# A change to a kernel

A Trainium2 kernel in Tile. Each change is traced through the code before it is run; then its result is given, and at the end why.

## The inputs

From the reference program:

~~~python
D_MODEL = 1024
BATCH = 1
SEQ = 1024
DEPTH = 2
GRID_W = 64
CTX_LEN = 256
N_MIXERS = 2
N_HEADS = 16
N_KV_HEADS = 4
HEAD_DIM = D_MODEL // N_HEADS
GQA_GROUP = N_HEADS // N_KV_HEADS
Q_DIM = N_HEADS * HEAD_DIM
KV_DIM = N_KV_HEADS * HEAD_DIM
ROPE_AXIS_DIM = HEAD_DIM // 2
ROPE_THETA = 10000.0
ATTN_SCALE = HEAD_DIM ** -0.5
Q_BLOCK = 128
FOURIER_GROUPS = 4
N_GROUPS = 4
EXPERTS_PER_GROUP = 8
N_EXPERTS = N_GROUPS * EXPERTS_PER_GROUP
TOP_K_IN_GROUP = 2
D_EXPERT = D_MODEL // 2
MOE_BLOCK = 128
N_ATTN_LAYERS = (DEPTH + N_MIXERS - 1) // N_MIXERS
N_FOURIER_LAYERS = DEPTH // N_MIXERS
EPS = 1e-6
kernel_name = 'hybrid_attn_fourier_hmoe_dit'
_drawn_inputs = setup_inputs
def setup_inputs(seed: int = 0) -> dict:
    key = jax.random.key(seed)
    ks = jax.random.split(key, 21)
    nrm = lambda k, shape, s: jax.random.normal(k, shape, jnp.float32) * s
    return {
        'x': nrm(ks[0], (BATCH, SEQ, D_MODEL), 1.0),
        'c': nrm(ks[1], (BATCH, D_MODEL), 1.0),
        'ctx': nrm(ks[2], (BATCH, CTX_LEN, D_MODEL), 1.0),
        'c_ctx': nrm(ks[3], (D_MODEL,), 1.0),
        'w_mod': nrm(ks[4], (DEPTH, D_MODEL, 6 * D_MODEL), 0.5 * D_MODEL ** -0.5),
        'b_mod': nrm(ks[5], (DEPTH, 6 * D_MODEL), 0.02),
        'norm_mix': 1.0 + nrm(ks[6], (DEPTH, D_MODEL), 0.02),
        'norm_ffn': 1.0 + nrm(ks[7], (DEPTH, D_MODEL), 0.02),
        'attn_w_qkv': nrm(ks[8], (N_ATTN_LAYERS, D_MODEL, Q_DIM + 2 * KV_DIM), D_MODEL ** -0.5),
        'attn_q_norm': 1.0 + nrm(ks[9], (N_ATTN_LAYERS, HEAD_DIM), 0.02),
        'attn_k_norm': 1.0 + nrm(ks[10], (N_ATTN_LAYERS, HEAD_DIM), 0.02),
        'attn_w_o': nrm(ks[11], (N_ATTN_LAYERS, Q_DIM, D_MODEL), Q_DIM ** -0.5),
        'fourier_w_o': nrm(ks[12], (N_FOURIER_LAYERS, D_MODEL, D_MODEL), D_MODEL ** -0.5),
        'moe_w_rg': nrm(ks[13], (DEPTH, D_MODEL, N_GROUPS), D_MODEL ** -0.5),
        'moe_b_rg': nrm(ks[14], (DEPTH, N_GROUPS), 0.01),
        'moe_w_re': nrm(ks[15], (DEPTH, D_MODEL, N_EXPERTS), D_MODEL ** -0.5),
        'moe_b_re': nrm(ks[16], (DEPTH, N_EXPERTS), 0.01),
        'moe_w1': nrm(ks[17], (DEPTH, N_EXPERTS, D_MODEL, D_EXPERT), D_MODEL ** -0.5),
        'moe_w3': nrm(ks[18], (DEPTH, N_EXPERTS, D_MODEL, D_EXPERT), D_MODEL ** -0.5),
        'moe_w2': nrm(ks[19], (DEPTH, N_EXPERTS, D_EXPERT, D_MODEL), D_EXPERT ** -0.5),
        'final_norm': 1.0 + nrm(ks[20], (D_MODEL,), 0.02),
    }
def setup_inputs(seed=0):
    import zlib
    import numpy as np
    out = dict(_drawn_inputs(seed))
    spreads = {}
    factors = {'ctx': 5.332,
     'norm_mix': 7.958,
     'norm_ffn': 3.563,
     'attn_q_norm': 8.0,
     'attn_k_norm': 8.0,
     'moe_b_rg': 6.341,
     'moe_b_re': 6.064,
     'final_norm': 2.953}
    for name, (base, spread) in spreads.items():
        noise = np.random.default_rng([zlib.crc32(name.encode()), seed]).standard_normal(out[name].shape)
        drawn = base * np.exp(spread * noise) if base else spread * noise
        out[name] = __import__('jax').numpy.asarray(drawn.astype(out[name].dtype))
    for name, factor in factors.items():
        out[name] = (out[name] * factor).astype(out[name].dtype)
    return out
~~~

## The kernel

This version passes the check below. Parts that the changes do not touch are left out, as marked.

~~~python
import math
from contextlib import ExitStack, contextmanager, nullcontext
import numpy as np
import concourse.bass as bass
import concourse.tile as tile
from concourse import mybir
from concourse.masks import make_identity
from concourse._compat import with_exitstack
F32 = mybir.dt.float32
F32R = mybir.dt.float32r
BF = mybir.dt.bfloat16
I32 = mybir.dt.int32
AF = mybir.ActivationFunctionType
OP = mybir.AluOpType
# ... lines 15 to 17 left out
P = 128
D = 1024
# ... lines 20 to 31 left out
DE = 512
EPS = 1e-6
CAP = 104
# ... lines 35 to 64 left out
    r = []
    for _ in range(2):
        b = v.astype(np.float32).view(np.uint32).astype(np.uint64)
        b = (b + 0x7FF + ((b >> 12) & 1)) & 0xFFFFF000
        r.append(b.astype(np.uint32).view(np.float32))
        v = v - r[-1]
    return r
def host_tables():
    f = np.float32
    half = 16
    inv = (f(10000.0) ** (-np.arange(half, dtype=f) / f(half))).astype(f)
    t = token_order()
    ar = (t // 64).astype(f)[:, None] * inv
    ac = (t % 64).astype(f)[:, None] * inv
    rc = np.concatenate([np.cos(ar), np.cos(ar), np.cos(ac), np.cos(ac)], 1).astype(f)
    rs = np.concatenate([-np.sin(ar), np.sin(ar), -np.sin(ac), np.sin(ac)], 1).astype(f)
    n = np.arange(512)
    ang = 2.0 * np.pi * ((n[:, None] * n[None, :]) % 1024) / 1024.0
    pc, ps = np.cos(ang) / 512.0, np.sin(ang) / 512.0
    sgn = 1.0 - 2.0 * (n % 2)
    c0 = ((sgn - 1.0) / 512.0)[None]
    m = np.arange(P)
    an2 = 2.0 * np.pi * ((m[:, None] * (m[None, :] + 1)) % 256) / 256.0
    cc, cs = np.cos(an2), np.sin(an2)
    cc[:, 127] *= 0.5
    ce = np.zeros((36, 4, P))
    ci = np.zeros((36, 4))
    ca = np.zeros((P, 4, 4))
    for i in range(4):
        ce[i, i] = ce[32 + i, i] = -sgn[:P] * np.where(m == 127, 0.5, 1.0)
        ci[i, i] = ci[32 + i, i] = 1.0
        ca[:, i, i] = 1.0
    alt = np.zeros((P, 2))
    alt[:, 0] = -sgn[:P] / 512.0
    r = {"rope_c": rc, "rope_s": rs, "dft_c0": c0, "dft_ce": ce, "dft_ci": ci, "dft_ca": ca, "dft_alt": alt,
         "dft_msk": (m[:, None] > 0)}
    r["dft_pc"] = pc
    for k, v in (("ps", ps), ("cc", cc), ("cs", cs)):
        r[f"dft_{k}h"], r[f"dft_{k}l"] = two_parts(v)
    return {k: v.astype(f) for k, v in r.items()}
class Ctx:
    def pool(self, st, name, bufs, side=None, psum=False):
        kw = {"space": PSUM} if psum else {}
        if side:
            kw["side"] = side
        return st.enter_context(self.tc.tile_pool(name=name, bufs=bufs, reuse_waits="tile", **kw))
@contextmanager
def behind(g, ins, engine=mybir.EngineType.SP):
    cur = g.nc.cur_bb.bb.instructions
    last = cur[-1]
    yield
    for i in cur[next(k for k in range(len(cur) - 1, -1, -1) if cur[k] is last) + 1:]:
        if i.engine == engine:
            g.tc.add_manual_dep(i, ins.name, mybir.DependencyInfo(mybir.DependencyClass.Sync, mybir.DependencyReason.DATA),
                                reason="behind")
def rsqrt(g, pool, dst, src, scale, shape, tag, pw=False):
    nc = g.nc
    v, a = (pool.tile([P] + shape[1:], F32, name=tag + x)[:shape[0]] for x in "va")
    nc.vector.tensor_scalar(v, src, scale, EPS, OP.mult, OP.add)
    if pw:
        g.pow = nc.gpsimd.tensor_tensor(dst, v, g.mhalf.to_broadcast(shape), OP.pow).ins
    else:
        nc.scalar.activation(a, v, AF.Sqrt)
        nc.vector.reciprocal(dst, a)
# ... lines 129 to 135 stand in the diff
class Place:
    def __init__(self, get, rows=False):
        self.get, self.rows = get, rows
    def tile(self, shape, dt, name):
        return self.get()
def set_raws(g, more=()):
    g.raws = list(more) + [g.raw] * 2
def load_piece(g, src, k, eng=None, order="(k p) n -> p k n"):
    t = raw_tile(g)
    eng = eng or g.nc.sync
    src = src.rearrange(order, p=P)
    ts = t if isinstance(t, list) else [t]
    k //= len(ts)
    for i, v in enumerate(ts):
        g.piece = eng.dma_start(v.rearrange("p (k n) -> p k n", k=k), src[:, k * i:k * i + k]).ins
    return t
def split_piece(g, t, hp, dst=None, lo_eng=None):
    nc = g.nc
    if dst is None:
        h, l = hp.tile([P, 2048], F32R, name="wh"), hp.tile([P, 2048], F32R, name="wl")
    else:
        h, l = dst[:, 0], dst[:, 1]
    nc.scalar.copy(h, t)
    (lo_eng or nc.vector).tensor_sub(l, t, h)
    return h, l
def mm3(nc, out, lh, ll, wh, wl, start, stop):
    nc.tensor.matmul(out, lh, wh, start=start, stop=False)
    nc.tensor.matmul(out, lh, wl, start=False, stop=False)
    nc.tensor.matmul(out, ll, wh, start=False, stop=stop)
def adaln_setup(g):
    nc = g.nc
    with g.tc.tile_pool(name="ada0", bufs=1) as p, g.tc.tile_pool(name="ada0p", bufs=1, space=PSUM) as pp:
        c16 = p.tile([16, P], F32, name="c16")
        nc.sync.dma_start(c16[0:8], g.a["c"].rearrange("o (k p) -> (o k) p", p=P))
        nc.sync.dma_start(c16[8:16], g.a["c_ctx"].rearrange("(k p) -> k p", p=P))
        pt = pp.tile([P, 16], F32, name="pt")
        nc.tensor.transpose(pt, c16, g.ident[:16, :16])
        nc.vector.memset(g.scol, 0.0)
        nc.scalar.activation(g.scol[:, :, 0:2].rearrange("p k c -> p c k"), pt.rearrange("p (c k) -> p c k", c=2), AF.Silu)
def adaln_group(g, l, gi, pp, wk, conds=1, tag=None, after=False):
    nc = g.nc
    box = {}
    def piece(k):
        if k == 0:
            box["ps"] = pp.tile([P, 512], F32, name="adap")
            b = g.a["b_mod"][l:l + 1, 2048 * gi:2048 * gi + 2048]
            for c in range(conds):
                nc.sync.dma_start(g.bm[c:128:32], b.rearrange("o (j n) -> (o j) n", j=4))
        ps = box["ps"]
        src = g.a["w_mod"][l, k * P:(k + 1) * P, 2048 * gi:2048 * gi + 2048]
        if after and k < 3:
            with g.tc.issue_after(g.qs_load.ins):
                w = load_piece(g, src, 1)
        else:
            w = load_piece(g, src, 1)
        for j in range(4):
            nc.tensor.matmul(ps[32 * j:32 * j + 32], g.scol[:, k], w[:, 512 * j:512 * j + 512],
                             start=(k == 0), stop=(k == KD - 1))
    def fin():
        row = wk.tile([P, 512], F32, name="adar", tag=tag or "adar")
        nc.vector.tensor_add(row, box["ps"], g.bm)
        return row
    return [lambda k=k: piece(k) for k in range(KD)] + [fin]
def adaln_store(g, l, gi, row):
    g.nc.sync.dma_start(g.mod[l][0:1, 2048 * gi:2048 * gi + 2048].rearrange("o (j n) -> (o j) n", j=4), row[0:128:32])
def bcast_row(g, dst, src_row, eng=None):
    n = src_row.shape[1]
    (eng or g.nc.gpsimd).dma_start(dst, bass.AP(tensor=src_row.tensor, offset=src_row.offset, ap=[[0, P], [1, n]]))
def load_x(g, dst, t, eng=None):
    nc = g.nc
    if t < 4:
        (eng or nc.sync).dma_start(dst, g.a["x"][0, t * P:(t + 1) * P])
    else:
        nc.gpsimd.indirect_dma_start(out=dst, out_offset=None, in_=g.a["x"].rearrange("b s d -> (b s) d"),
                                     in_offset=bass.IndirectOffsetOnAxis(ap=g.rev[:, t - 4:t - 3], axis=0))
def row_stats(g, pool, x, dst, tag, junk=None, n=P, pw=False):
# ... lines 212 to 215 left out
    g.act = nc.scalar.activation(junk, x, AF.Square, accum_out=ss).ins
    rsqrt(g, pool, dst, ss, 1.0 / D, [n, 1], tag, pw)
def phase_qkv(g):
# ... lines 219 to 224 left out
    with ExitStack() as st:
        hp = g.pool(st, "qkw", 2)
        one = g.pool(st, "qk1", 1)
        w0 = g.Xp.tile([P, 2, 2, 2048], F32, name="X")
# ... lines 229 to 233 left out
        sub = ExitStack()
        wk = g.pool(sub, "qk", 2)
        order = list(range(NT, NTA)) + list(range(NT))
        xs = {}
        def s0(t):
# ... lines 239 to 243 left out
            rs = wk.tile([P, 1], F32, name="rs")
            row_stats(g, wk, x, rs, "st")
            nc.vector.tensor_scalar(x, x, rs, None, OP.mult)
            xs[t] = x
        nm8 = one.tile([8, P], F32, name="nm8")
# ... lines 249 to 263 left out
        gain = one.tile([P, 2, 2, HD], F32, name="gain")
        T = one.tile([P, 2, 2, NT, HD], F32, name="T")
        for b in early:
            g.raws.remove(b)
        w0 = g.Xp.tile([P, 2, 2, 2048], F32R, name="X")
# ... lines 269 to 281 left out
        modT = one.tile([P, 16, 2], F32, name="modT")
# ... lines 283 to 289 left out
        nmc = one.tile([P, KD], F32, name="nmc")
        nc.vector.tensor_copy(nmc, ptn[:, 0, :8])
        Ac = one.tile([P, 2, KD], F32, name="Ac")
        for c in range(2):
            nc.vector.scalar_tensor_tensor(Ac[:, c], modT[:, 8:16, c], 1.0, nmc, OP.add, OP.mult)
# ... lines 295 to 308 left out
        def s1(t):
            lat = t < NT
            c = 0 if lat else 1
            if t not in xs:
                s0(t)
            x = xs.pop(t)
# ... lines 315 to 333 left out
        def s2(t, W, fill):
# ... lines 335 to 338 left out
            nc.scalar.copy(g.V[:, t], kv[:, 256:512])
# ... lines 340 to 342 left out
            nc.scalar.copy(kcat[:, :, 0], kf)
            nc.scalar.copy(kcat[:, :, 1], kf)
            nc.vector.tensor_sub(kcat[:, :, 2], kf, kcat[:, :, 0])
            ks[t] = kcat
        def s3(t):
            kcat = ks.pop(t)
            def hi():
# ... lines 350 to 352 left out
                nc.scalar.copy(g.KS[:, :, t * P:(t + 1) * P], pk)
# ... lines 354 to 361 left out
        for i, t in enumerate(order):
# ... lines 363 to 368 left out
            if i == WQ_AT:
                with tc.issue_after(g.sq):
# ... lines 371 to 373 left out
        sub.close()
        wk = g.pool(st, "qk2", 2)
# ... lines 376 to 383 left out
        def q2(t, nb, fill):
# ... lines 385 to 389 left out
            with tc.issue_after(g.sq):
                finish()
            def parts():
                qcat = cat.tile([P, 8, 2, HD], F32R, name="cat")
                nc.scalar.copy(qcat[:, :, 0], qf)
                nc.vector.tensor_sub(qcat[:, :, 1], qf, qcat[:, :, 0])
                qs_[t, nb] = qcat
            todo.append(parts)
# ... lines 398 to 401 left out
        def q3(t, nb):
            qcat = qs_.pop((t, nb))
            qs = wk.tile([P, 8, P], F32R, name="qst", bufs=1)
            def part(u):
# ... lines 406 to 409 left out
                nc.scalar.copy(qs[:, hs], pq)
# ... lines 411 to 443 left out
def smax_steps(g, u, qs, wk, pp, tag, tagt, bufs=None):
# ... lines 445 to 466 left out
    def fin():
        mc = box["mc"]
        for h in range(2):
# ... lines 470 to 472 left out
            nc.scalar.copy(qm[64:66, h], pt[:2])
    todo += [negate, fin]
    return qm, todo
def norm_rope(g, wk, ps, nh, out, T, gain):
# ... lines 477 to 480 left out
    g.sq = nc.scalar.activation(sq, src, AF.Square).ins
    ss = wk.tile([P, nh], F32, name=tag + "ss")
    nc.vector.reduce_sum(ss, sq, axis=AX.X)
    rs = wk.tile([P, nh], F32, name=tag + "rs")
    rsqrt(g, wk, rs, ss, 1.0 / HD, [P, nh], tag)
    rb = rs[:, :, None].to_broadcast([P, nh, HD])
# ... lines 487 to 501 left out
def phase_attn(g):
    nc, tc, a = g.nc, g.tc, g.a
    with ExitStack() as st:
        pp = g.pool(st, "atP", 2)
        wk = g.pool(st, "at", 2)
# ... lines 507 to 522 left out
        def main(u, fill):
# ... lines 524 to 596 left out
            nc.scalar.copy(ou, po)
# ... lines 598 to 601 left out
            def total():
# ... lines 603 to 607 left out
                nc.scalar.copy(su, ps)
# ... lines 609 to 614 left out
        for l, gi in ((0, 1), (0, 2), (1, 0), (1, 1), (1, 2)):
            steps = adaln_group(g, l, gi, po_, wk, after=not ada)
# ... lines 617 to 620 left out
        for i, u in enumerate(units):
            queries(i + 2)
            f1 = smax(i + 1) if i + 1 < len(units) else []
            if i == 6:
                with tc.issue_after(g.qs_load.ins):
# ... lines 626 to 636 left out
        wl = W[k // 2][1].rearrange("p (k n) -> p k n", k=2)[:, k % 2, ns]
        mm3(nc, ps, oh[:, k], ol[:, k], wh, wl, k == 0, k == KD - 1)
def fold_steps(g, pool):
# ... lines 640 to 649 left out
    def combine(q, n):
        r = box[q, n]
        ws = [pool.tile([P, 512], F32, name=f"fs{i}") for i in range(2)]
        for w, op in zip(ws, (OP.add, OP.subtract)):
# ... lines 654 to 656 left out
    def part(q, n, i):
        w = box[q, n][i]
        h = pool.tile([P, 512], F32R, name="fh", bufs=1)
        nc.scalar.copy(h, w)
# ... lines 661 to 689 left out
def phase_wo(g):
    nc, tc, a = g.nc, g.tc, g.a
    mo = Moe(g, 0)
    mo.begin()
    with ExitStack() as st:
# ... lines 695 to 698 left out
        with ExitStack() as sw:
            wk = g.pool(sw, "wo", 2)
            one = g.pool(sw, "wo1", 1)
            hp = g.pool(sw, "wow", 2)
            pm = g.pool(sw, "wom", 2, psum=True)
            G1 = one.tile([P, D], F32, name="G1")
            bcast_row(g, G1, g.mod[0][0:1, 2 * D:3 * D], nc.sync)
            def split(t):
# ... lines 707 to 709 left out
                g.act = nc.scalar.copy(oh, o).ins
# ... lines 711 to 718 left out
            fold = fold_steps(g, g.pool(sf, "fold", 2, side="right"))
            xs = {}
            def fetch(t):
                xs[t] = wk.tile([P, D], F32, name="x")
                load_x(g, xs[t], t, nc.scalar)
# ... lines 724 to 727 left out
            for t in range(NT):
                oh, ol = O.pop(t)
                x = xs.pop(t)
# ... lines 731 to 737 left out
                def folds(p):
                    for _ in range(min(FOLDS[t][p], len(fold))):
                        with tc.issue_after(g.act):
                            fold.pop(0)()
# ... lines 742 to 780 left out
        with tc.issue_after(g.lt):
# ... lines 782 to 784 left out
def route_setup(g, mo, one, wk):
    nc, a, l = g.nc, g.a, mo.l
    r = Ctx()
    r.A2 = one.tile([P, D], F32, name="A2")
    r.B2 = one.tile([P, D], F32, name="B2")
# ... lines 790 to 794 left out
    def gain():
        nc.vector.scalar_tensor_tensor(nf, r.A2, 1.0, nf, OP.add, OP.mult)
        nc.scalar.copy(r.A2.rearrange("t (q j p) -> t q j p", q=2, j=4), nf.rearrange("t (q p j) -> t q j p", q=2, j=4))
    r.gain = gain
    r.W = one.tile([P, KD, 64], F32, name="Wr")
# ... lines 800 to 804 left out
    r.bias = one.tile([P, NG + NE], F32, name="br")
    bcast_row(g, r.bias[:, :NG], a["moe_b_rg"][l:l + 1])
    bcast_row(g, r.bias[:, NG:], a["moe_b_re"][l:l + 1])
    r.H, r.X, r.l = mo.H, mo.X, mo.l
    r.u, r.hT, r.rs, r.order, r.rsp = {}, {}, {}, [], one
# ... lines 810 to 818 left out
def route_stats(g, r, t, x1, wk, junk):
    r.rs[t] = r.rsp.tile([P, 1], F32, name=f"rs{t}")
    row_stats(g, wk, x1, r.rs[t], "rst", junk, pw=t == POW_TILE)
    g.nc.sync.dma_start(r.X[t * P:(t + 1) * P], x1)
def transposed(g, h, hT, pt_, act=False):
    nc = g.nc
    for q in range(2):
# ... lines 826 to 828 left out
        i = (nc.scalar.copy if q or act else nc.vector.tensor_copy)(hT[:, 4 * q:4 * q + 4], pt)
    g.act = i.ins
def route_transpose(g, r, t, wk, pt_):
# ... lines 832 to 837 left out
    r.h = nc.vector.scalar_tensor_tensor(u, u, r.rs[t], r.B2, OP.mult, OP.add).ins
    r.last = (nc.sync if r.l or t < NT - 1 else nc.scalar).dma_start(r.H[t * P:(t + 1) * P], u).ins
    r.order.append(t)
def logits(g, r, hT, n, wk, pt_):
# ... lines 842 to 847 left out
    g.act = g.lt = nc.scalar.copy(lt, pl).ins
# ... lines 849 to 852 left out
def route_logits(g, r, b, wk, pt_):
    p = logits(g, r, r.hT.pop(b), 2, wk, pt_)
    for i in range(2):
        g.nc.vector.scalar_tensor_tensor(g.LG[:, 2 * b + i], p[:, i], r.rs[r.order[2 * b + i]], r.bias, OP.mult, OP.add)
# ... lines 857 to 860 left out
def route_begin(g, m, l):
# ... lines 862 to 864 left out
    m.posm = m.one.tile(sh, F32, name="posm")
    m.posb = m.one.tile(sh, BF, name="posb")
    m.OHb = m.one.tile(sh, BF, name="OHb")
    m.val = m.one.tile([P, NT, NE, 5], BF, name="val")
    m.extra = m.one.tile([P, 1], I32, name="extra")
    m.te = m.one.tile([P, 2, NX], F32, name="te")
    nc.gpsimd.tensor_scalar(m.val[:, :, :, 0], g.thi[l][:, :, None].to_broadcast(sh), 1.0, None, OP.mult)
    nc.gpsimd.tensor_scalar(m.val[:, :, :, 1], g.pcol[:, None, :].to_broadcast(sh), 1.0, None, OP.mult)
def route_part(g, m, n0, n1, buf=None, pt_=None):
# ... lines 874 to 876 left out
    with ExitStack() as st:
# ... lines 878 to 880 left out
        V = nc.vector
# ... lines 882 to 908 left out
        V.scalar_tensor_tensor(les, oh1, -3.0e38, le, OP.mult, OP.add)
# ... lines 910 to 926 left out
        V.scalar_tensor_tensor(m.posm[:, ns], pre, 1.0, m.OHb[:, ns], OP.add, OP.mult)
        V.tensor_copy(m.posb[:, ns], m.posm[:, ns])
        ex = T("ex", N, NG)
        V.tensor_tensor(ex, lg[:, :, 0], gm.to_broadcast([P, N, NG]), OP.subtract)
# ... lines 931 to 938 left out
        o1, o2 = (oh.rearrange("p t g e -> p t (g e)") for oh in (oh1, oh2))
# ... lines 940 to 943 left out
        V.tensor_scalar(w1, e2, 1.0, None, OP.add)
# ... lines 945 to 950 left out
        V.tensor_mul(o1, o1, w1[:, :, None].to_broadcast(sh))
        V.tensor_mul(o2, o2, w2[:, :, None].to_broadcast(sh))
        G = o1
        V.tensor_add(G, o1, o2)
# ... lines 955 to 958 left out
        if n1 == NT:
            m.cnt = m.one.tile([P, NE], F32, name="cnt")
            V.tensor_copy(m.cnt, cnt)
def route_extra(g, m, t):
    V = g.nc.vector
# ... lines 964 to 972 left out
    for s_ in (1, 2, 4, 8, 16):
        V.tensor_copy(oth[:, :s_], cur[:, :s_])
        V.tensor_add(oth[:, s_:], cur[:, s_:], cur[:, :NE - s_])
# ... lines 976 to 983 left out
    V.tensor_scalar(m.te[:, 1], m.te[:, 1], float(CAP), float(CAP), OP.mult, OP.add)
def slot_index(g, m, wk, pp, n, posm, val, tag):
# ... lines 986 to 998 left out
    nc.vector.tensor_scalar(row, pi[:, :, 1], float(SEQ), None, OP.add)
    idx = wk.tile([CAP, n], I32, name="idx" + tag, bufs=b)
    g.idx = nc.vector.tensor_add(idx, row, pi[:, :, 0]).ins
# ... lines 1002 to 1004 left out
class Moe:
    def __init__(self, g, l):
        self.g, self.l = g, l
        self.H, self.X = g.Hs[l], g.Xs[l]
# ... lines 1009 to 1020 left out
        self.wk = self.g.pool(st, "mo", bufs)
# ... lines 1022 to 1026 left out
    def quarter(self, t, i):
# ... lines 1028 to 1030 left out
        nc.scalar.copy(h, t)
# ... lines 1032 to 1036 left out
        if pool:
            self.sub = i.ins
        else:
            self.vsub = i.ins
        return h, l
    def finish_late(self):
        for l, t, h in self.late:
            self.vsub = self.g.nc.vector.tensor_sub(l, t, h).ins
        self.late = []
        self.feed()
    def place(self, get, rows=False):
        self.g.raws.insert(0, Place(get, rows))
# ... lines 1049 to 1053 left out
    def resume(self, ins):
        self.limit = len(self.order)
        with behind(self.g, ins):
            self.feed()
    def begin_weights(self, r, last=None):
        self.limit = min(self.limit, NHELD)
        with behind(self.g, r.h) if last else self.g.tc.issue_after(r.last):
# ... lines 1061 to 1069 left out
                del self.raw[i]
            self.ns += 1
            self.feed()
    def get(self, n):
        self.split(n + AHEAD)
        return self.sp.pop(n)
    def load(self, which, e, i, eng=None):
        src = self.w[which][e]
        n = src.shape[-2] // 2
        src = src[..., i * n:(i + 1) * n, :]
        if len(src.shape) == 3:
            src = src.rearrange("o r n -> (o r) n")
        t = load_piece(self.g, src, n // P, eng, "(p k) n -> p k n")
        self.piece = self.g.piece
        return t
    def gather(self, xg, idx, src=None):
        self.last = self.g.nc.gpsimd.indirect_dma_start(out=xg, out_offset=None, in_=self.H if src is None else src,
                                            in_offset=bass.IndirectOffsetOnAxis(ap=idx, axis=0),
                                            bounds_check=SEQ - 1, oob_is_err=False)
    def xin(self, xg):
        g, nc = self.g, self.g.nc
        xh = self.wk.tile([P, KD, CAP], F32R, name="xh")
        xl = self.wk.tile([P, KD, CAP], F32R, name="xl")
        for q in range(2):
            pt = self.ps.tile([P, 4, CAP], F32, name="pt", bufs=2)
            for j in range(4):
                nc.tensor.transpose(pt[:, j], xg[:, (4 * q + j) * P:(4 * q + j + 1) * P], g.ident[:CAP, :CAP])
            nc.scalar.copy(xh[:, 4 * q:4 * q + 4], pt)
            nc.vector.tensor_sub(xl[:, 4 * q:4 * q + 4], pt, xh[:, 4 * q:4 * q + 4])
        return xh, xl
    def psum(self, name, bufs=1):
        return self.ps.tile([CAP, 512], F32, name=name, bufs=bufs)
    def mm(self, out, x, piece, i, n=0, kpp=2):
        hv, lv = (t.rearrange("p (k n) -> p k n", k=kpp)[:, :, n * 512:(n + 1) * 512] for t in piece)
        for j in range(kpp):
            k = i * kpp + j
            mm3(self.g.nc, out, x[0][:, k], x[1][:, k], hv[:, j], lv[:, j], k == 0, k == 4 * kpp - 1)
    def hidden(self, h1, h3):
        nc = self.g.nc
        s_ = self.wk.tile([CAP, DE], F32, name="s", bufs=1)
        h1, h3 = (h.rearrange("t (i p j) -> t i j p", i=2, j=2) for h in (h1, h3))
        sv = s_.rearrange("t (i j p) -> t i j p", i=2, j=2)
        nc.scalar.activation(sv, h1, AF.Silu)
        gg = self.wk.tile([P, DE], F32, name="gg", bufs=1)[:CAP]
        nc.vector.tensor_mul(gg.rearrange("t (i j p) -> t i j p", i=2, j=2), sv, h3)
        return gg
    def gT(self, gg):
        nc = self.g.nc
        pt = self.ps.tile([P, 4, CAP], F32, name="pt", bufs=2)
        for j in range(4):
            nc.tensor.transpose(pt[:, j], gg[:, j * P:(j + 1) * P], self.g.ident[:CAP, :CAP])
        gh = self.wk.tile([P, 4, CAP], F32R, name="gh")
        gl = self.wk.tile([P, 4, CAP], F32R, name="gl")
        nc.scalar.copy(gh, pt)
        nc.vector.tensor_sub(gl, pt, gh)
        return gh, gl
    def store(self, py, idx, gate):
        nc = self.g.nc
        y = self.wk.tile([CAP, D], F32, name="y")
        for n in range(2):
            ns = slice(n * 512, (n + 1) * 512)
            nc.vector.scalar_tensor_tensor(y[:, ns], py[n], gate, self.G2[:CAP, ns], OP.mult, OP.mult)
        return y, lambda: nc.gpsimd.indirect_dma_start(
            out=self.X, out_offset=bass.IndirectOffsetOnAxis(ap=idx, axis=0), in_=y, in_offset=None,
# ... lines 1134 to 1140 stand in the diff
            bcast_row(self.g, self.G2, self.g.mod[self.l][0:1, 5 * D:6 * D], self.g.nc.sync)
    def next_norm(self):
        g, nc = self.g, self.g.nc
        if self.l:
            with g.tc.issue_after(self.piece):
                bcast_row(g, self.V, g.a["final_norm"].rearrange("(o d) -> o d", o=1), nc.sync)
            return
        bcast_row(g, self.G2, g.a["norm_mix"][1:2], nc.sync)
        bcast_row(g, self.V, g.mod[1][0:1, D:2 * D], nc.sync)
        nc.vector.scalar_tensor_tensor(self.V, self.V, 1.0, self.G2, OP.add, OP.mult)
        self.tab = {}
    def table(self, n):
        with self.g.tc.issue_after(self.piece):
            self.tab[n] = dft_table(self.g, self.vec, n)
    def begin(self):
        self.st = ExitStack()
        self.m = Ctx()
        self.m.one = self.g.one
    def open_vectors(self, side=None):
        self.vst = ExitStack()
        vec = self.vec = self.g.pool(self.vst, "vec", 1, side=side)
        self.G2, self.V = (vec.tile([P, D], F32, name=n) for n in ("G2", "V"))
    def open_weights(self, side=None):
        g = self.g
        self.hp = g.pool(self.st, "mow", NSP, side=side)
        g.raws[:0] = [Place(lambda n=n: g.wowA.tile([P, 2048], F32, name=n)) for n in ("wh", "wl", "wh", "wl")]
        self.use(NRAW[self.l])
    def use(self, n):
        self.nraw += n
        self.feed()
def phase_moe(g, mo, after=None, fin=None):
    nc, tc = g.nc, g.tc
    m = mo.m
    info = {}
    with mo.st as st:
        mo.pools(st, 2)
        xgs = [mo.wk.tile([CAP, D], F32, name="xg", bufs=GA) for i in range(GA)]
        nc.gpsimd.memset(xgs[0], 0.0)
        def prep(b, n=IB):
            idx, gate = slot_index(g, m, mo.wk, mo.ps, n, lambda e: m.posb[:, :, b + e], lambda e, t: m.val[:, t, b + e], str(n))
            for e in range(n):
                info[b + e] = idx[:, e:e + 1], gate[:, e:e + 1]
        def gather(e):
            if e < NE:
                mo.gather(xgs[e % GA], info[e][0])
        prep(0, 1)
        gather(0)
        first = mo.last.ins
        with tc.issue_after(first):
            free = nc.gpsimd.memset(mo.wk.tile([P, 1], F32, name="behind", bufs=1), 0.0).ins
            for t in xgs[1:]:
                nc.gpsimd.memset(t, 0.0)
        with behind(g, free, mybir.EngineType.DVE):
            mo.finish_late()
            prep(1, 3)
        mo.resume(first)
        for e in range(1, GA):
            gather(e)
        X = {0: mo.xin(xgs[0])}
        gather(GA)
        k = 0
        prev = None
        for e in range(NE + 1):
            if e == DROP1[0]:
                mo.drop(DROP1[1][mo.l], lambda b: b.rows)
# ... lines 1206 to 1227 left out
            if late:
                late_st = mo.store(py, *info[e - 1])
                with tc.issue_after(mo.sub):
                    late_st[1]()
            if e < NE:
# ... lines 1233 to 1237 left out
                if e == 0:
                    with tc.issue_after(mo.vsub):
                        prep(IB)
                gather(e + 1 + GA)
            def third():
                nonlocal k
                h3 = mo.psum("h3")
                for i in range(4):
                    mo.mm(h3, X[e], mo.get(k + i), i)
                    if e and i == 1 and not early and not late:
                        with tc.issue_after(mo.vsub):
# ... lines 1249 to 1278 left out
            elif e:
                y, add = st_[0]
                if fin and e == NE:
                    xr = xgs[e % GA]
                    nc.vector.tensor_add(xr, xr, y)
                    fin.rows(mo.wk, xr, info[e - 1][0])
                if 1 < e < NE:
                    with tc.issue_after(mo.sub):
                        add()
                else:
                    add()
    if not fin:
        state = after()
    with ExitStack() as st:
        mo.pools(st, 1)
        wk = mo.wk
        mo.hp = g.pool(st, "mow", 2)
# ... lines 1296 to 1301 left out
        with tc.For_i(0, nx, 1):
            nc.vector.tensor_scalar(it, it, 1.0, None, OP.add)
# ... lines 1304 to 1318 left out
            nc.vector.tensor_scalar(pb, pq, ef[:, 1:2], None, OP.subtract)
# ... lines 1320 to 1345 left out
            if fin:
                mo.gather(xg, idx, mo.X)
                fin.rows(wk, xg, idx)
# ... lines 1349 to 1353 left out
def dft_table(g, pool, name, tag=None, eng=None):
# ... lines 1355 to 1358 left out
    g.table = (eng or g.nc.sync).dma_start(t.bitcast(F32), src).ins
    return t
class Fourier:
    order = [0, 4, 1, 5, 2, 6, 3, 7]
    def __init__(self, g, mo):
        nc = g.nc
        self.g = g
        self.st, self.sA, self.sC = ExitStack(), ExitStack(), ExitStack()
        fp = g.pool(self.st, "foF", 1)
        self.FE = fp.tile([68, 512], F32R, name="FE")
        self.F5 = [fp.tile([P, 4, 2], F32R, name=f"F5{w}") for w in range(2)]
        self.F5E = fp.tile([68, 2], F32R, name="F5E")
        fa = self.fa = g.pool(self.sA, "foA", 1, side="right")
        self.pc = dft_table(g, g.raw, "pc", "raw").bitcast(F32)
        g.tc.add_manual_dep(g.table, mo.vsub.name,
                            mybir.DependencyInfo(mybir.DependencyClass.Sync, mybir.DependencyReason.DATA),
                            reason="behind the rows' sums")
        t = mo.tab
        self.cc, self.cs, self.ce, self.ci, self.ca, self.alt, self.c0 = (
            (t["cch"], t["ccl"]), (t["csh"], t["csl"]), t["ce"], t["ci"], t["ca"], t["alt"].bitcast(F32), t["c0"])
        self.e0 = fa.tile([1, 512], F32R, name="e0")
        self.B1 = fa.tile([1, D], F32, name="B1")
        nc.sync.dma_start(self.B1, g.mod[1][0:1, 0:D])
        self.ue = fa.tile([36, 512], F32R, name="ue")
        self.u5e = fa.tile([36, 2], F32R, name="u5e")
        self.zero = fa.tile([P, 16], F32R, name="zero")
        for t in (self.FE, self.F5E, self.ue, self.u5e, self.zero, self.e0):
            nc.gpsimd.memset(t.bitcast(F32), 0.0)
        nc.gpsimd.memset(self.e0[0:1, 0:1].bitcast(F32), 2.0)
    def run(self, mo):
        g, nc, a = self.g, self.g.nc, self.g.a
        sW, sV = ExitStack(), mo.vst
        self.combine(mo)
        mo = Moe(g, 1)
        mo.begin()
        self.transform(sW)
        sV.close()
        route_begin(g, mo.m, 1)
        self.project(sW, mo)
        return mo
    def combine(self, mo):
        g, nc = self.g, self.g.nc
        pc, c0, e0, alt, zero, A1 = self.pc, self.c0, self.e0, self.alt, self.zero, mo.V
        OQ = self.OQ = [g.wowA.tile([P, 4, 512], F32R, name="wh") for _ in range(2)]
        self.pu = g.pool(self.sA, "fou", 6, psum=True)
        self.pe = g.pool(self.sA, "foe", 1, psum=True)
        U = self.U = [self.pu.tile([P, 512], F32, name="u") for _ in range(4)]
        UE = self.UE = self.pe.tile([4, 512], F32, name="ue")
        U5 = self.U5 = self.pe.tile([P, 16], F32, name="u5")
        W = g.pool(self.st, "foP", 1)
        self.WP = [W.tile([P, 4, D], F32R, name=f"WP{w}") for w in range(2)]
        with self.sC as sC:
            one = g.pool(sC, "foC", 1)
            wk = g.pool(sC, "fo", 2)
            def fold(dst, src, op, copy):
                v = src.rearrange("p (g c) -> p g c", g=4)
                g.last_fold = nc.vector.tensor_tensor(dst[:, :, 1:128], v[:, :, 1:128], v[:, :, 255:128:-1], op).ins
                if op == OP.add:
                    copy(dst[:, :, 0:129:128], v[:, :, 0:129:128])
            def parts_of(f, pool, name):
                h, lo = (pool.tile(list(f.shape), F32R, name=name + w) for w in "hl")
                nc.scalar.copy(h, f)
                nc.vector.tensor_sub(lo, f, h)
                return h, lo
# ... lines 1423 to 1436 stand in the diff
                f = []
                for s_ in range(2):
                    u = one.tile([P, D], F32, name=f"u{s_}")
                    nc.vector.tensor_mul(u, g.X[:, i + 4 * s_], A1)
# ... lines 1441 to 1451 stand in the diff
                nc.tensor.matmul(UE, b[0:1, :, 128], rhs, start=start, stop=False)
            def parts(i):
                r0, r1, add, dif = xs[i]
                nc.scalar.activation(add[0], add[0], AF.Copy, scale=r0)
                ef = wk.tile([P, 4, 129], F32, name="ef")
                ief = nc.vector.scalar_tensor_tensor(ef, add[1], r1, add[0], OP.mult, OP.add).ins
                last = i == 3
                for q in range(4):
                    nc.tensor.matmul(U[q], ef[:, q, 0:P], pc[:, i], start=False, stop=last)
                nc.tensor.matmul(UE, ef[:, :, 128], pc[:, i], start=False, stop=last)
                if i == 0:
                    nc.tensor.matmul(U5, ef[:, 0, 0:P], zero.bitcast(F32), start=True, stop=False)
                nc.tensor.matmul(U5[0:4, 8:10], ef[:, :, 128], alt, start=False, stop=False)
# ... lines 1465 to 1474 stand in the diff
                        nc.scalar.activation(bf, add[1][0:1], AF.Copy, scale=r1[0:1])
# ... lines 1476 to 1493 stand in the diff
                nc.sync.dma_start(self.WP[w].bitcast(F32), g.Wf[0, w].rearrange("q p n -> p q n"))
    def transform(self, sW):
        g, nc, a = self.g, self.g.nc, self.g.a
        pu, pe_, U, UE, U5, ps_ = self.pu, self.pe, self.U, self.UE, self.U5, self.ps
        FE, F5, F5E, OQ, cc, cs, ce, ca, ci = (self.FE, self.F5, self.F5E, self.OQ, self.cc, self.cs,
                                                   self.ce, self.ca, self.ci)
        ue, u5e, zero = self.ue, self.u5e, self.zero
        W = g.pool(sW, "foW", 1)
        FP = self.FP = [W.tile([P, 4, 512], F32R, name=f"FP{w}") for w in range(2)]
        WQ = W.tile([P, 4, D], F32R, name="WQ")
        WE = self.WE = W.tile([68, D], F32R, name="WE")
        nc.gpsimd.memset(WE.bitcast(F32), 0.0)
        for j, k in ((0, 0), (32, 1), (64, 0)):
            nc.sync.dma_start(WE[j:j + 4].bitcast(F32), g.We[k])
        nc.sync.dma_start(WQ.bitcast(F32), g.Wf[1, 0].rearrange("q p n -> p q n"))
        with self.sA, ExitStack() as sU:
            wk = g.pool(sU, "fU", 2)
            uw = [g.raw.tile([P, 4, 512], F32R, name="raw") for _ in range(2)]
            def split(ps, d=None):
                if d is None:
                    t = g.atq.tile([P, 2, 512], F32R, name="qs")
                    d = t[:, 0], t[:, 1]
                h, lo = d
                nc.scalar.copy(h, ps)
                nc.vector.tensor_sub(lo, ps, h)
                return h, lo
            def stack(t, ps, n):
                nc.scalar.copy(t[0:4], ps)
                if n == 3:
                    nc.scalar.copy(t[32:36], ps)
                nc.vector.tensor_sub(t[32 * n - 32:32 * n - 28], ps, t[0:4])
            def rows(q):
                u = pu.tile([P, 512], F32, name="u")
                qs = slice(q * P, q * P + P)
                for i in range(4):
                    mm3(nc, u, OQ[0][:, i, qs], OQ[1][:, i, qs], ps_[0][:, i], ps_[1][:, i], i == 0, i == 3)
                return u
            def even(q):
                f = pu.tile([P, 512], F32, name="u")
                mm3(nc, f, cc[0], cc[1], *us[q], True, False)
                nc.tensor.matmul(f, ce[:, q], ue, start=False, stop=True)
                nc.scalar.copy(FP[0][:, q], f)
                nc.vector.tensor_sub(FP[1][:, q], f, FP[0][:, q])
                for w in range(2):
                    nc.tensor.matmul(fe, ca[:, q], us[q][w], start=(q == 0 and w == 0), stop=False)
            us = [split(U[q], (uw[0][:, q], uw[1][:, q])) for q in range(4)]
            O = [rows(0), rows(1)]
            stack(ue, UE, 2)
            u5 = split(U5[:, 0:8], [wk.tile([P, 8], F32R, name=f"u5{w}") for w in "hl"])
            stack(u5e, U5[0:4, 8:10], 2)
            fe = pe_.tile([4, 512], F32, name="ue")
            even(0)
            O.append(rows(2))
            even(1)
            O.append(rows(3))
            wl = [g.wowA.tile([P, 2, D], F32R, name="wl") for _ in range(2)]
            for i, t in enumerate(wl):
                nc.sync.dma_start(t.bitcast(F32), g.Wf[1, 1, 2 * i:2 * i + 2].rearrange("q p n -> p q n"))
            self.WQ = [[WQ[:, q] for q in range(4)], [wl[q // 2][:, q % 2] for q in range(4)]]
            ous = [split(O[0])]
            even(2)
            ous.append(split(O[1]))
            even(3)
            nc.tensor.matmul(fe, ci, ue, start=False, stop=True)
            stack(FE, fe, 3)
            f5 = pe_.tile([P, 16], F32, name="u5")
# ... lines 1560 to 1567 left out
            for q in range(4):
# ... lines 1569 to 1572 left out
                nc.scalar.copy(OQ[0][:, q], f)
                nc.vector.tensor_sub(OQ[1][:, q], f, OQ[0][:, q])
            nc.scalar.copy(F5[0].rearrange("p g c -> p (g c)"), f5[:, 0:8])
            nc.vector.tensor_sub(F5[1].rearrange("p g c -> p (g c)"), f5[:, 0:8], F5[0].rearrange("p g c -> p (g c)"))
            stack(F5E, f5[0:4, 8:10], 3)
    def project(self, sW, mo):
        g, nc, a = self.g, self.g.nc, self.g.a
        FP, FE, F5, F5E, OQ, WP, WQ, WE = self.FP, self.FE, self.F5, self.F5E, self.OQ, self.WP, self.WQ, self.WE
        with ExitStack() as st:
# ... lines 1582 to 1586 left out
            with sW:
                one = g.pool(sW, "fw1", 3)
                pm = g.pool(sW, "fwm", 4, psum=True)
                msk = one.tile([P, 1], F32, name="msk", bufs=1)
# ... lines 1591 to 1593 left out
                def product(i, between):
                    ts = slice(i * P, i * P + P)
                    x0, x1 = g.X[:, i], g.X[:, i + 4]
                    for n in range(2):
# ... lines 1598 to 1602 left out
                        ye = one.tile([P, 512], F32, name="ye")
                        if i:
                            nc.scalar.copy(ye, ps)
# ... lines 1606 to 1611 left out
                    for n in range(2):
                        ns = slice(n * 512, n * 512 + 512)
                        ps = pm.tile([P, 512], F32, name="mm")
                        for q in range(4):
# ... lines 1616 to 1619 left out
                            mm3(nc, ps, OQ[0][:, q, ts], OQ[1][:, q, ts], WQ[0][q][:, ns], WQ[1][q][:, ns], q == 0, q == 3)
                        yo = one.tile([P, 512], F32, name="yo")
                        nc.scalar.copy(yo, ps)
                        if i:
                            nc.vector.tensor_add(x0[:, ns], x0[:, ns], ps)
                        else:
                            nc.vector.scalar_tensor_tensor(x0[:, ns], ps, msk, x0[:, ns], OP.mult, OP.add)
# ... lines 1627 to 1629 left out
                    for t in (i, i + 4):
                        route_stats(g, r, t, g.X[:, t], rwk, one.tile([P, 512], F32, name="ye").bitcast(BF))
# ... lines 1632 to 1636 left out
                for i in range(4):
# ... lines 1638 to 1641 left out
                    if i == 2:
                        route_part(g, mo.m, *ROUTE_F[0], one.tile([P, 512], F32, name="yo"), pt_)
# ... lines 1644 to 1650 left out
            with g.tc.issue_after(g.lt):
                mo.split(NSP - 1)
            route_part(g, mo.m, *ROUTE_F[1])
def store_rows(g, dst, src, t):
    nc = g.nc
    if t < 4:
        return nc.sync.dma_start(dst[t * P:(t + 1) * P], src)
    return nc.gpsimd.indirect_dma_start(out=dst, out_offset=bass.IndirectOffsetOnAxis(ap=g.rev[:, t - 4:t - 3], axis=0),
                                        in_=src, in_offset=None)
class Final:
    def __init__(self, g, mo, out):
        self.g, self.mo, self.out = g, mo, out
    def norm(self, wk, x, n=P):
        g = self.g
        rs = wk.tile([P, 1], F32, name="frs")[:n]
        t = raw_tile(g)
        t = t[0] if isinstance(t, list) else t
        row_stats(g, wk, x, rs, "fst", t[:n, :D // 2].bitcast(BF), n)
        g.nc.vector.scalar_tensor_tensor(x, x, rs, self.mo.V[:n], OP.mult, OP.mult)
    def load(self):
        self.xs = {t: self.mo.load_back(t) for t in ORDER}
    def tiles(self, wk):
        g = self.g
        xs = self.xs
        n = 2
        for t0 in range(0, NT, n):
            ss = wk.tile([P, n], F32, name="ftss")
            for i, t in enumerate(ORDER[t0:t0 + n]):
                junk = raw_tile(g)
                junk = (junk[0] if isinstance(junk, list) else junk)[:, :D // 2].bitcast(BF)
                g.nc.scalar.activation(junk, xs[t], AF.Square, accum_out=ss[:, i:i + 1])
            rs = wk.tile([P, n], F32, name="ftrs")
            rsqrt(g, wk, rs, ss, 1.0 / D, [P, n], "ft")
            for i, t in enumerate(ORDER[t0:t0 + n]):
                x = xs[t]
                g.nc.vector.scalar_tensor_tensor(x, x, rs[:, i:i + 1], self.mo.V, OP.mult, OP.mult)
                d = store_rows(g, self.out, x, t).ins
                g.tc.declare_no_dep(d, group="rows", reason="different rows")
                g.tc.add_to_no_dep_group("rows", d)
    def rows(self, wk, x, idx):
        g, V = self.g, self.g.nc.vector
        self.norm(wk, x, CAP)
        r, a, b = (wk.tile([CAP, 1], F32, name=f"fr{i}") for i in range(3))
        V.tensor_copy(r, idx)
        V.tensor_scalar(a, r, -2.0, 1536.0, OP.mult, OP.add)
        V.tensor_scalar(b, r, 512.0, None, OP.is_gt)
        V.tensor_mul(a, a, b)
        V.scalar_tensor_tensor(a, r, 1024.0, a, OP.is_lt, OP.mult)
        ix = wk.tile([CAP, 1], I32, name="frx")
        V.tensor_add(ix, r, a)
        g.nc.gpsimd.indirect_dma_start(out=self.out, out_offset=bass.IndirectOffsetOnAxis(ap=ix, axis=0), in_=x,
                                       in_offset=None, bounds_check=SEQ - 1, oob_is_err=False)
def consts(g, const):
    nc = g.nc
    with g.tc.tile_pool(name="const0", bufs=1) as tmp:
        def iota(name, shape, pattern, base, mult, dt=F32, pool=const):
            t = pool.tile(shape, dt, name=name)
            nc.gpsimd.iota(t, pattern=pattern, base=base, channel_multiplier=mult, allow_small_or_imprecise_dtypes=True)
# ... lines 1709 to 1723 left out
        nc.vector.tensor_scalar(r2, rf, 1023.5, -512.0, OP.is_gt, OP.mult)
# ... lines 1725 to 1733 left out
def kernel_body(ctx: ExitStack, tc: tile.TileContext, a, out):
# ... lines 1735 to 1772 left out
        g.X = g.Xp.tile([P, NT, D], F32, name="X")
        g.wowA = g.pool(ctx, "wowA", 2, side="right")
# ... lines 1775 to 1777 left out
    g.one = g.pool(ctx, "mo1", 1)
    mo = phase_wo(g)
    fo = phase_moe(g, mo, lambda: Fourier(g, mo))
    mo = fo.run(mo)
    phase_moe(g, mo, fin=Final(g, mo, out))
# ... lines 1783 to 1800 left out
~~~

## The check

Each version is built for the chip and then run in the instruction-level simulator with its race detector on. The run must end, and the outputs must be finite and agree with the reference within bounds. A version can fail by a data race, a semaphore race, a deadlock, NaN or inf, wrong values, a read of memory that it has not written, or a refusal by the build. The simulator fills memory that was never written with NaN and refuses most reads of bytes that still belong to an earlier tile. Tile gives a tile its slot at its first write; tiles of one tag take their slots in the order in which the code first writes them, while other ready work may be reordered; a deadlock over slots is found when the kernel is built. The race detector takes semaphore waits and drains, with what follows from them, as order. Queue order serves between TensorE's matmuls and transposes, except in the row-tile case below; on another engine it does not order a compute instruction's write after an earlier compute instruction's read, whatever the distance. It also counts as data races, when nothing orders them, two engines on one PSUM bank and 32-partition quadrant, reads included; two matmuls from different row tiles of one tiling mode into one bank and quadrant; and two Pool instructions in which different Q7 cores both read or both write the same 16 partitions, the cores being counted from each operand's start partition. A wait on an engine's compute instruction covers its earlier compute instructions. Most reads of SBUF or PSUM bytes last written under another tensor's name are refused, padding included.

## Change 1, to the kernel above

~~~diff
--- before.py
+++ after.py
@@ -129,7 +129,7 @@
     nc.vector.tensor_mul(a, dst, dst)
     nc.vector.tensor_mul(a, a, v)
     nc.vector.tensor_scalar(a, a, -0.5, 1.5, OP.mult, OP.add)
-    nc.vector.tensor_mul(dst, dst, a)
+    g.rsqrt = nc.vector.tensor_mul(dst, dst, a).ins
 def raw_tile(g):
     g.raws.append(g.raws.pop(0))
     return g.raws[-1].tile([P, 2048], F32, name="raw")
@@ -1134,7 +1134,9 @@
             bounds_check=SEQ - 1, oob_is_err=False, compute_op=OP.add)
     def load_back(self, t):
         g = self.g
-        self.back = g.nc.sync.dma_start(g.X[:, t], self.X[t * P:(t + 1) * P]).ins
+        i = (g.nc.scalar if t == 4 else g.nc.sync).dma_start(g.X[:, t], self.X[t * P:(t + 1) * P]).ins
+        if t != 4:
+            self.back = i
         return g.X[:, t]
     def vectors(self):
         with self.g.tc.issue_after(self.piece):
@@ -1423,14 +1425,15 @@
             bs = one.tile([1, 4, 129], F32, name="bs")
             fold(bs, self.B1, OP.add, nc.vector.tensor_copy)
             bs = parts_of(bs, one, "bs")
-            sub = [one.tile([P, 4, 128], F32, name=f"sub{j}") for j in range(4)]
+            sub = [one.tile([P, 4, 128], F32, name=f"sub{j}") for j in range(8)]
+            nc.scalar.activation(one.tile([1, 4], F32, name="root"), self.e0[0:1, 0:4].bitcast(F32), AF.Sqrt)
             for v in sub:
                 nc.gpsimd.memset(v[:, :, 0:1], 0.0)
             xs = {}
             def rows(i, after=None):
                 ss = wk.tile([P, 2], F32, name="frss")
                 for s_ in range(2):
-                    x = mo.load_back(i + 4 * s_)
+                    x = g.X[:, i + 4 * s_]
                     nc.scalar.activation(one.tile([P, D], BF, name="junk"), x, AF.Square, accum_out=ss[:, s_:s_ + 1])
                 rs = wk.tile([P, 2], F32, name="frs")
                 rsqrt(g, wk, rs, ss, 1.0 / D, [P, 2], "fst")
@@ -1441,11 +1444,11 @@
                     add = wk.tile([P, 4, 129], F32, name=f"add{s_}")
                     with g.tc.issue_after(after[0]) if after and s_ else nullcontext():
                         fold(add, u, OP.add, nc.scalar.copy)
-                    fold(sub[2 * (i % 2) + s_], u, OP.subtract, None)
+                    fold(sub[2 * i + s_], u, OP.subtract, None)
                     f.append(add)
                 if i == 0:
                     self.first = g.last_fold
-                xs[i] = rs[:, 0:1], rs[:, 1:2], f, sub[2 * (i % 2):][:2]
+                xs[i] = rs[:, 0:1], rs[:, 1:2], f, sub[2 * i:][:2]
             def row_products(b, rhs, start=False):
                 for q in range(4):
                     nc.tensor.matmul(U[q], b[0:1, q, 0:P], rhs, start=start, stop=False)
@@ -1465,10 +1468,6 @@
                 for q in range(4):
                     nc.tensor.matmul(U5[:, 2 * q:2 * q + 2], ef[:, q, 0:P], alt, start=False, stop=last and q == 3)
                 after = ief, nc.scalar.activation(dif[0], dif[0], AF.Copy, scale=r0).ins
-                ov, o1 = (v.rearrange("p g c -> p (g c)") for v in dif)
-                nc.vector.scalar_tensor_tensor(ov, o1, r1, ov, OP.mult, OP.subtract)
-                nc.scalar.copy(OQ[0][:, i], ov)
-                nc.vector.tensor_sub(OQ[1][:, i], ov, OQ[0][:, i])
                 if i == 0:
                     bf = one.tile([1, 4, 129], F32, name="bf")
                     with g.tc.issue_after(after[1]):
@@ -1476,18 +1475,31 @@
                         for b in parts_of(bf, one, "b"):
                             row_products(b, c0)
                 return after
+            def odd(i):
+                r0, r1, add, dif = xs[i]
+                ov, o1 = (v.rearrange("p g c -> p (g c)") for v in dif)
+                nc.vector.scalar_tensor_tensor(ov, o1, r1, ov, OP.mult, OP.subtract)
+                nc.scalar.copy(OQ[0][:, i], ov)
+                nc.vector.tensor_sub(OQ[1][:, i], ov, OQ[0][:, i])
+            for i in range(4):
+                for s_ in range(2):
+                    mo.load_back(i + 4 * s_)
             rows(0)
             with g.tc.issue_after(self.first):
                 for w, b in enumerate(bs):
                     row_products(b, e0, w == 0)
+            with g.tc.issue_after(g.rsqrt):
+                rows(1)
             after = parts(0)
-            rows(1, after)
-            with g.tc.issue_after(after[1]):
+            with g.tc.issue_after(after[0]):
                 rows(2)
             parts(1)
             rows(3)
             parts(2)
-            parts(3)
+            after = parts(3)
+            with g.tc.issue_after(after[0]):
+                for i in range(4):
+                    odd(i)
             with g.tc.issue_after(mo.back):
                 self.ps = [dft_table(g, g.wowA, "ps" + w, "wl") for w in "hl"]
             for w in range(2):
~~~

### Trace

1. The diff, hunk by hunk.
 - `rsqrt`: the last Vector multiply is kept as `g.rsqrt`. No buffer changes.
 - `load_back`: tile 4 goes on the Scalar queue. `self.back` is then set only for other tiles. It touches `g.X[:, t]` and the DRAM `self.X`.
 - `combine` setup: `sub` goes from 4 to 8 tiles of [P, 4, 128] F32 in `foC` (bufs 1). A [1, 4] tile `root` receives a Sqrt of `e0`. The memset loop covers all 8 `sub` tiles.
 - `rows`: `x` is now `g.X[:, i + 4 * s_]`, with no load inside.
 - `rows`: the subtract folds go to `sub[2 * i + s_]`, and `xs[i]` stores that pair.
 - `parts`: the three lines that form the odd half and write `OQ[0]`, `OQ[1]` leave.
 - New `odd(i)` holds those lines. All loads are traced first, `rows(1)` moves before `parts(0)`, and `odd(0..3)` follow `parts(3)` under `issue_after(after[0])`.

2. `g.rsqrt`. Is it set before `issue_after(g.rsqrt)` uses it? `rows(0)` calls `rsqrt(g, wk, rs, ss, 1.0 / D, [P, 2], "fst")`, which ends in the new assignment. `g` is a `Ctx` object, so the attribute does not hide the module function `rsqrt`. The block adds edges only to Vector instructions of `rows(1)`, and they point back to an instruction of `rows(0)`. Nothing of `rows(0)` waits on `rows(1)` by this edge, so it closes.

3. `load_back`. The loop visits t = 0, 4, 1, 5, 2, 6, 3, 7. `self.back` ends as the load of tile 7 on the Sync queue, so `issue_after(mo.back)` has a Sync target, and `dft_table` issues on Sync. Tile 4 is a plain copy of [128, 1024] F32 on the Scalar queue, which may issue DMAs. Could its landing be missed by the Square that reads it? The Square reads `g.X[:, 4]`, the same tile and name the DMA writes, traced afterwards, so Tile generates the wait. The reads in `rows(i)` take indices i and i + 4, all eight of which the loop has loaded before `rows(0)`. The Trainium skill ("DMA: Bandwidth & Descriptors") says a completion semaphore, not a shared queue, is what orders dependent DMAs. That applies between the earlier writes to `self.X` and these loads, and Tile's tracked dependencies supply it.

4. The `root` instruction. Input: `self.e0[0:1, 0:4].bitcast(F32)`, written by `nc.gpsimd.memset(t.bitcast(F32), 0.0)` and then 2.0 into element 0. The values are 2, 0, 0, 0, so the square roots are finite. Both operands are SBUF on partition 0 and Sqrt is legal on the Scalar engine. Nobody reads `root`. Closed.

5. `sub`. Each tile is 4 * 128 * 4 = 2048 bytes per partition, so four more add 8192 bytes, plus the small `root`. The other live pools are partly in omitted lines, so the total cannot be formed and no space finding follows. The indices are 0,1 for i = 0; 2,3 for i = 1; 4,5 for i = 2; 6,7 for i = 3, all below 8. Column 0 is memset for all eight and columns 1:128 come from `fold`. The tiles now live until `odd(i)`, and each i owns its pair, so no overwrite occurs.

6. `add` tiles. `add{s_}` has two slots in `wk` (`g.pool(sC, "fo", 2)`). `rows(0)` takes slot A and `rows(1)` slot B. `rows(2)` needs slot A. Its readers are `parts(0)`: the `AF.Copy` on `add[0]`, the `ef` instruction, and the `bf` Copy of `add[1][0:1]`. All are traced before `rows(2)`. `rows(3)` needs B, freed by `parts(1)`, also traced earlier. `odd` unpacks `add` but no instruction in it reads `add`. This tag closes.

7. `frs` tiles. `rs = wk.tile([P, 2], F32, name="frs")` also has two slots, and `xs[i] = rs[:, 0:1], rs[:, 1:2], f, ...` keeps views of it. Who reads them last?
 - Before the change, `parts(i)` used r0 and r1 in every role, including the odd line, so `frs` of i was free after `parts(i)`.
 - Now `odd(i)` runs `nc.vector.scalar_tensor_tensor(ov, o1, r1, ov, OP.mult, OP.subtract)`, where `r1` is column 1 of that tile. Its life reaches to `odd(i)`, after `parts(3)`.
 First writes, through the reciprocal into `dst` in `rsqrt`: i = 0 takes slot 0 and i = 1 takes slot 1. For i = 2, a slot is needed: that of i = 0 waits for the read in `odd(0)`, and that of i = 1 waits for the read in `odd(1)`. A release depends on all accessors of the tile, so neither slot frees earlier.

8. Can `odd(0)` or `odd(1)` be scheduled ahead of the third `frs`, since ready work may be reordered? `odd(0)` needs only `dif` of i = 0 and `frs` of i = 0, so by data alone it could. But all four sit under `with g.tc.issue_after(after[0])`, with `after = parts(3)`. `after[0]` is `ief`, a Vector instruction, and the Vector instruction of `odd(0)` that reads `r1` gets an edge to it. `ief` in `parts(3)` is `scalar_tensor_tensor(ef, add[1], r1, add[0], ...)`, whose `r1` is in `frs` of i = 3. That tile is the fourth of its tag and is first written after the third. The chain is:
 - `odd(0)` waits for `ief` of `parts(3)`;
 - `ief` waits for `frs` of i = 3, which comes after `frs` of i = 2;
 - `frs` of i = 2 waits for the release of i = 0 or i = 1;
 - those releases wait for `odd(0)` or `odd(1)`.
 The same edge holds `odd(1)`. With two slots and four live tiles there is no schedule that breaks the ring.

9. Might the tile have more slots than two? The allocation carries no `bufs=`, and `wk` in `combine` is created with 2. The line is unchanged context in the diff. A tag by name or by the variable `rs` gives the same sharing across the four calls. The count stays at two.

10. Remaining places. `row_products(b, e0, w == 0)` starts the `U` groups under `issue_after(self.first)`, and `self.first` is set in `rows(0)`; `parts(0)` still follows it. `OQ[0][:, i]` and `OQ[1][:, i]` are written for i = 0..3 before `transform` reads them. `odd` uses one Scalar copy between two Vector instructions, tracked by tile. `u0`/`u1` have one slot each, and their folds are the last readers inside each `rows`. None adds a fault.

11. Weighing. The loads, the `sub` indices and the `add` slots hold. Space cannot be totalled. The fault met is the `frs` tag: four tiles must live until `odd`, two slots exist, and the edge to `parts(3)` prevents an early release. It is independent of schedule and should appear while the kernel is built, as a deadlock over slots.

Verdict before the run: it deadlocks (chance of passing: 3 in 100).

### Result

The version deadlocked.

~~~text
DeadlockException: Deadlock detected!
Tile frs_13801 (needed by I-13806, InstReciprocal from kernel.py::128) is waiting for a slot of tag 'frs' (without tag= or offset=, a tile's tag is its name) of pool 'fo' (bufs=2); all of that tag's slots are held by frs_13706, frs_13743.
Tile u5_14048 (needed by I-14049, InstMatmult from kernel.py::1572) is waiting for a slot of tag 'u5' (without tag= or offset=, a tile's tag is its name) of pool 'foe' (bufs=1); all of that tag's slots are held by u5_13656.
Tile wl_14016 (needed by I-14018, InstDMACopy from kernel.py::1563) is waiting for a slot of tag 'wl' (without tag= or offset=, a tile's tag is its name) of pool 'wowA' (bufs=2); all of that tag's slots are held by wl_13904, wl_13906.
If the tiles on a line above must be live at the same time, raise bufs= for their tag or give some of them another tag.
  line 1809, in kernel: with tile.TileContext(nc) as tc:
~~~

## Trying a fix

Steps 7 and 8 found this ring: frs_13801 is the tile of `rows(2)`, and frs_13706 and frs_13743 are those of `rows(0)` and `rows(1)`. The `u5` and `wl` lines are stalled later work. Four slots supply the lives that the deferred `odd` needs.

~~~diff
--- before.py
+++ after.py
@@ -1436,5 +1436,5 @@
                     x = g.X[:, i + 4 * s_]
                     nc.scalar.activation(one.tile([P, D], BF, name="junk"), x, AF.Square, accum_out=ss[:, s_:s_ + 1])
-                rs = wk.tile([P, 2], F32, name="frs")
+                rs = wk.tile([P, 2], F32, name="frs", bufs=4)
                 rsqrt(g, wk, rs, ss, 1.0 / D, [P, 2], "fst")
                 f = []
~~~

Each of the four `rows` calls then owns an `frs` slot, so `ief` of `parts(3)` no longer depends on a release by `odd`. The `add`, `ef` and `sub` lives close as printed. Two more slots hold 8 bytes of data each per partition before padding. The remaining risks are space, since `sub` already adds 8192 bytes and left-out pools prevent a total, and a second fault hidden by the deadlock. Chance of passing: 87 in 100.

The patched version passed the check.

The pass confirms that four slots for `frs` break the ring, and that the space which the forecast left open suffices; the patched version was not run on a chip. The patch cures the fault and adds no ordering edge. It gives up 16 bytes of data per partition before padding and no part of the change. The printed code shows no other tag of `rows` or `parts` whose live tiles outnumber its slots.

## Why change 1 failed

The deciding rule is Tile's slot rule: tiles of one tag share the slots of `bufs`, and a slot frees only after the last use of its tile. The check text gives the order of the first writes, and the message names the tag, its two slots and the tiles that hold them. Before the change `parts(i)` made the last `r1` read, so no `frs` tile had to outlive its own `parts`. The build stops while ordering instructions, so there is no program.

The trace in hindsight. The verdict before the run was right, and steps 7 and 8 decided it: the late `r1` read, then the ring through `ief` of `parts(3)`. Step 1 is false in one count: "the three lines that form the odd half" are four removed lines, the `ov, o1` view line included; nothing rests on it. Step 5 left the space total open because of left-out lines; the patched version, with the same eight `sub` tiles and two more `frs` slots, settles that they fit. Step 9's count of two slots is the bufs=2 of the message. The trace named no second fault, and the passing run showed none.

To carry over. When a read is moved out of a per-iteration step to behind a later iteration, count the tiles of every tag it still reads, small per-row scalars included, against that tag's slots (the `bufs=` of the allocation if it carries one, else the pool's `bufs`), and check whether an `issue_after` edge or a data dependency makes that read wait for a tile that needs its slot.
